# A change to a kernel

A Trainium2 kernel in raw Bass. Each change is traced through the code before it is run; then its result is given, and at the end why.

## The inputs

From the reference program:

~~~python
D_MODEL = 1024
BATCH = 1
SEQ = 256
DEPTH = 2
DEC_BATCH = 8
DEC_SEQ = 8
PAST_LEN = 2048
PAGE_SIZE = 128
N_META = 16
MIX_WIDTH = D_MODEL
POOL_WIDTH = MIX_WIDTH // 2
CONV_WIDTH = MIX_WIDTH - POOL_WIDTH
POOL_WINDOWS = (2, 4, 8, 16)
N_POOL_GROUPS = len(POOL_WINDOWS)
POOL_GROUP = POOL_WIDTH // N_POOL_GROUPS
POOL_BUF = max(POOL_WINDOWS) - 1
CONV_KERNEL = 31
CONV_BUF = CONV_KERNEL - 1
IN_COLS = POOL_WIDTH + 2 * CONV_WIDTH
D_FF = ((8 * D_MODEL // 3 + 255) // 256) * 256
N_EXPERTS = 8
TOP_K = 2
EXPERT_FF = 7 * D_MODEL // 2
N_DENSE = (DEPTH + 1) // 2
N_MOE = DEPTH // 2
RMS_EPS = 1e-6
LN_EPS = 1e-5
kernel_name = 'hybrid_pool_conformer_conv_decoder_step'
_drawn_inputs = setup_inputs
def setup_inputs(seed: int = 0) -> dict:
    key = jax.random.key(seed)
    ks = jax.random.split(key, 24)
    f32 = jnp.float32
    def nrm(k, shape, scale):
        return jax.random.normal(k, shape, f32) * scale
    return {
        'x_prompt': nrm(ks[0], (BATCH, SEQ, D_MODEL), 1.0),
        'x_sample': nrm(ks[1], (DEC_BATCH, DEC_SEQ, D_MODEL), 1.0),
        'state_pool': nrm(ks[2], (DEPTH, DEC_BATCH, POOL_BUF, POOL_WIDTH), 1.0),
        'state_conv': nrm(ks[3], (DEPTH, DEC_BATCH, CONV_BUF, CONV_WIDTH), 0.5),
        'meta_tokens': nrm(ks[4], (N_META, D_MODEL), 1.0),
        'norm1_g': 1.0 + nrm(ks[5], (DEPTH, D_MODEL), 0.02),
        'w_in': nrm(ks[6], (DEPTH, D_MODEL, IN_COLS), D_MODEL ** -0.5),
        'pool_w': nrm(ks[7], (DEPTH, N_POOL_GROUPS, POOL_GROUP, POOL_GROUP), POOL_GROUP ** -0.5),
        'pool_scale': 1.0 + nrm(ks[8], (DEPTH, POOL_WIDTH), 0.02),
        'conv_dw_w': nrm(ks[9], (DEPTH, CONV_KERNEL, CONV_WIDTH), CONV_KERNEL ** -0.5),
        'conv_dw_b': nrm(ks[10], (DEPTH, CONV_WIDTH), 0.02),
        'conv_ln_g': 1.0 + nrm(ks[11], (DEPTH, CONV_WIDTH), 0.02),
        'conv_ln_b': nrm(ks[12], (DEPTH, CONV_WIDTH), 0.02),
        'conv_pw_w': nrm(ks[13], (DEPTH, CONV_WIDTH, CONV_WIDTH), CONV_WIDTH ** -0.5),
        'w_out': nrm(ks[14], (DEPTH, MIX_WIDTH, D_MODEL), MIX_WIDTH ** -0.5),
        'norm2_g': 1.0 + nrm(ks[15], (DEPTH, D_MODEL), 0.02),
        'ffn_w_gate': nrm(ks[16], (N_DENSE, D_MODEL, D_FF), D_MODEL ** -0.5),
        'ffn_w_up': nrm(ks[17], (N_DENSE, D_MODEL, D_FF), D_MODEL ** -0.5),
        'ffn_w_down': nrm(ks[18], (N_DENSE, D_FF, D_MODEL), D_FF ** -0.5),
        'router_w': nrm(ks[19], (N_MOE, D_MODEL, N_EXPERTS), D_MODEL ** -0.5),
        'moe_w_gate': nrm(ks[20], (N_MOE, N_EXPERTS, D_MODEL, EXPERT_FF), D_MODEL ** -0.5),
        'moe_w_up': nrm(ks[21], (N_MOE, N_EXPERTS, D_MODEL, EXPERT_FF), D_MODEL ** -0.5),
        'moe_w_down': nrm(ks[22], (N_MOE, N_EXPERTS, EXPERT_FF, D_MODEL), EXPERT_FF ** -0.5),
        'final_norm_g': 1.0 + nrm(ks[23], (D_MODEL,), 0.02),
    }
def setup_inputs(seed=0):
    import zlib
    import numpy as np
    out = dict(_drawn_inputs(seed))
    spreads = {}
    factors = {}
    for name, (base, spread) in spreads.items():
        noise = np.random.default_rng([zlib.crc32(name.encode()), seed]).standard_normal(out[name].shape)
        drawn = base * np.exp(spread * noise) if base else spread * noise
        out[name] = jnp.asarray(drawn.astype(out[name].dtype))
    for name, factor in factors.items():
        out[name] = (out[name] * factor).astype(out[name].dtype)
    return out
~~~

## The kernel

This version passes the check below. Parts that the changes do not touch are left out, as marked.

~~~python
from contextlib import ExitStack
import concourse.bass as bass
from concourse import mybir
F32 = mybir.dt.float32
F32R = mybir.dt.float32r
I32 = mybir.dt.int32
# ... lines 7 to 12 stand in the diff
RAW = 6
SPLIT = 3
SLOT = 2048
RSQRT_SEED = float(0x5F3759DF)
def hybrid_trunk(nc, x_prompt, x_sample, state_pool, state_conv, meta_tokens, norm1_g, w_in, pool_w,
# ... lines 18 to 20 left out
    D = x_prompt.shape[2]
    SEQ, META = x_prompt.shape[1], meta_tokens.shape[0]
    DB, DS = x_sample.shape[0], x_sample.shape[1]
# ... lines 24 to 29 left out
    NE = router_w.shape[2]
    EF = moe_w_gate.shape[3]
    KD = D // P
    TP = META + SEQ
    T = TP + DB * DS
    TT = T // 3
# ... lines 36 to 40 left out
    PSEG, CSEG = PB + TP, CB + TP
    PS1, CS1 = PB + DS, CB + DS
    PEXT, CEXT = PSEG + DB * PS1, CSEG + DB * CS1
    HB = DB // 2
    WIN_ORDER = [2, 4, 3, 5, 1, 0]
    POOL_ORDER = (2, 3, 0, 1)
# ... lines 47 to 53 left out
    S_POOL_W, S_PW, S_OUT = S_LATE + 1, S_LATE + 2, S_LATE + 3
    MIX_SLOTS = 12 + N_DIAG
    DOWN_PARTS = [[6, 6, 5, 5], [6, 6, 5, 5], [8, 8, 6], [8, 8, 6]]
    FFN_BASE = MIX_SLOTS
    N_GU = 2 * (FF // 256)
    DOWN_BASE = FFN_BASE + N_GU
    MIX_BASE = [0, DOWN_BASE + sum(len(x) for x in DOWN_PARTS)]
    MOE_BASE = MIX_BASE[1] + MIX_SLOTS
# ... lines 62 to 74 stand in the diff
        for name in names:
            GROUP[name] = len(GROUP)
    plan(*[("x", k) for k in range(KD)], ("params",))
    for l in range(L):
# ... lines 79 to 88 left out
        plan(*[("state", l, i) for i in range(5)])
        if l == 0:
# ... lines 91 to 96 stand in the diff
        def sb(name, shape, dt=F32, at=ctx):
            return at.enter_context(nc.sbuf_tensor(name, shape, dt))
        raw = sb("raw", [P, RAW, SLOT])
        w_hi = sb("w_hi", [P, SPLIT, SLOT], F32R)
        w_lo = sb("w_lo", [P, SPLIT, SLOT], F32R)
        h = sb("h", [P, KD, T])
# ... lines 103 to 109 stand in the diff
        params = sb("params", [P, 64 + L * KC * TAPS])
        rw = sb("rw", [P, KD, NE])
        rwg = sb("rwg", [P, KD, NE])
        nt = sb("nt", [P, 3, 4])
# ... lines 114 to 153 left out
        moe = ctx
# ... lines 155 to 200 stand in the diff
        mm_done, evac = sem("mm_done"), sem("evac")
        consts = sem("consts")
        x_landed, par_landed, past_landed = sem("x_landed"), sem("par_landed"), sem("past_landed")
        x_hi_done, x_lo_done = sem("x_hi_done"), sem("x_lo_done")
        sq_ready, sums_done, sums_read = sem("sq_ready"), sem("sums_done"), sem("sums_read")
        ext_zero = sem("ext_zero")
        z_scaled, tanh_done, v_done = sem("z_scaled"), sem("tanh_done"), sem("v_done")
        pooled, pooled_hi, pooled_lo = sem("pooled"), sem("pooled_hi"), sem("pooled_lo")
# ... lines 209 to 212 left out
        diag_hi_done, diag_lo_done, factors_done = sem("diag_hi_done"), sem("diag_lo_done"), sem("factors_done")
        ln_centred, ln_sq = sem("ln_centred"), sem("ln_sq")
        ln_scaled, ln_act, ln_lo = sem("ln_scaled"), sem("ln_act"), sem("ln_lo")
        sq_pair, sq_sum = sem("sq_pair"), sem("sq_sum")
        packed = sem("packed")
        rw_landed, conv_step = sem("rw_landed"), sem("conv_step")
        gate_scaled, silu_done = sem("gate_scaled"), sem("silu_done")
        f_ready, f_hi_done, f_lo_done = sem("f_ready"), sem("f_hi_done"), sem("f_lo_done")
# ... lines 221 to 235 stand in the diff
            return GROUP[[("x", k), ("wout", 0, k), ("down", k)][i]] + 1
# ... lines 237 to 373 left out
        def split_hi_pass(act, p, i):
            n = MOE_BASE + i
            r, hi, _ = parts(n)
# ... lines 377 to 379 left out
        def split_lo_pass(dve, p, i):
            r, hi, lo = parts(MOE_BASE + i)
# ... lines 382 to 385 left out
        def _(sp):
            def reuse(n):
                sp.wait_ge(lo_done, n - RAW + 1)
            for t, r, m, name, row in PIECES:
                sp.dma_start(x_tok[r:r + m, t, :], SRC[name][row:row + m, :]).then_inc(x_landed, 16)
            for n, (src, nk, ncol) in enumerate(SLOTS):
                if is_diag(n):
                    continue
                if n >= RAW:
# ... lines 395 to 400 stand in the diff
                    todo += [(up_slot(j) + i, moe_w_up, i, j) for i in (0, 1)]
                    for jj in ([j - 1] if j else []) + ([j] if j == NJ - 1 else []):
                        todo += [(down_slot(jj) + i, moe_w_down, i, jj) for i in (0, 1)]
                    for i, w, half, jj in todo:
# ... lines 405 to 407 left out
                        if w is moe_w_down:
                            src = we[:, (4 * jj + 2 * half) * P:(4 * jj + 2 * half + 2) * P, :]
                            src = src.rearrange("a (k p) n -> p (a k) n", p=P)
                            dst = raw_slot(n).rearrange("p (k n) -> p k n", k=2)
                        else:
                            src = we[:, 4 * half * P:4 * (half + 1) * P, 512 * jj:512 * (jj + 1)]
# ... lines 414 to 419 stand in the diff
            n_over = sp.value_load(eids[0:1, 6:7], min_val=0, max_val=5)
            with sp.If(n_over > 0):
                with sp.Fori(0, n_over) as i:
# ... lines 423 to 428 stand in the diff
                    sp.wait_ge(fin_out, t + 1)
                    sp.dma_start(DST[name][row:row + m, :], yt[r:r + m, t, :]).then_inc(stored, 16)
                    n_out += 1
            sp.wait_ge(stored, 16 * n_out)
            sp.wait_ge(state_stored, 16 * 5 * L)
        @block.gpsimd
        def _(pool):
            step = [0]
            def link(ins):
                step[0] += 1
                ins.then_inc(pool_step, 1)
                pool.wait_ge(pool_step, step[0])
            link(nc.gpsimd.memset(ident[:], 0.0))
            link(nc.gpsimd.affine_select(out=ident[:], in_=ident[:], compare_op=ALU.not_equal, fill=1.0,
                                         base=0, pattern=[[-1, P]], channel_multiplier=1))
            link(nc.gpsimd.memset(ones[:], 1.0))
# ... lines 445 to 452 stand in the diff
                link(nc.gpsimd.memset(inv_cnt[:, t:t + 1], 1.0 / (t + 1)))
            nc.gpsimd.sem_inc(consts, 1)
# ... lines 455 to 477 left out
            def mixer_layer(l):
# ... lines 479 to 538 left out
                for i, (dst, rows) in enumerate(state_dsts(l)):
                    pool.wait_ge(evac, GROUP[("state", l, i)] + 1)
                    pool.dma_start(dst, state_io[0:rows, i, :]).then_inc(state_stored, 16)
# ... lines 542 to 544 left out
            def fold(x, out):
                n = 2 * NE
                while n > 2:
# ... lines 548 to 553 stand in the diff
            link(nc.gpsimd.tensor_tensor(n_chunks[:], over[:, 0, :], over[:, 1, :], ALU.add))
            link(nc.gpsimd.memset(key[:, 0, 0:1], 0.0))
            for e in range(1, NE):
                link(nc.gpsimd.tensor_tensor(key[:, 0, e:e + 1], key[:, 0, e - 1:e], n_chunks[:, e - 1:e], ALU.add))
            link(nc.gpsimd.tensor_copy(key_sum[:], key[:, 0, NE - 1:NE]))
            link(nc.gpsimd.tensor_scalar(key[:, 1, :], key[:, 0, :], 2.0, None, ALU.add))
            link(nc.gpsimd.tensor_scalar(key[:, 0, :], key[:, 0, :], 1.0, None, ALU.add))
            link(nc.gpsimd.tensor_tensor(key[:], key[:], over[:], ALU.mult))
            flat = key[:].rearrange("p c e -> p (c e)")
            for i in range(6):
# ... lines 564 to 584 stand in the diff
                while at[0] <= min(n, MOE_BASE - 1):
# ... lines 586 to 593 left out
        def split_hi_gu(act, i, s):
            r, hi, _ = parts(FFN_BASE + s)
# ... lines 596 to 598 left out
        def split_lo_gu(dve, i, s):
            r, hi, lo = parts(FFN_BASE + s)
# ... lines 601 to 603 left out
        def _(act):
# ... lines 605 to 712 left out
            for i, (_, rows) in enumerate(state_dsts(1)):
                q = GROUP[("state", 1, i)]
                act.wait_ge(mm_done, q + 1)
                nc.scalar.activation(state_io[0:rows, i, :], ps[0:rows, q % MM_BANKS, :], ACT.Copy).then_inc(evac, 1)
# ... lines 717 to 723 stand in the diff
                act.wait_ge(gather_done, p * 2 + 2)
# ... lines 725 to 737 stand in the diff
                        c = p * NJ + j
                        if i == gate_slot(j) + 1:
# ... lines 740 to 751 stand in the diff
                    if i == 0:
# ... lines 753 to 757 left out
            act.wait_ge(extra_done, 1)
            n_over = act.value_load(eids[0:1, 6:7], min_val=0, max_val=5)
            with act.If(n_over > 0):
                with act.Fori(0, n_over) as i:
# ... lines 762 to 770 stand in the diff
            step = [0]
            def link(ins):
                step[0] += 1
                ins.then_inc(dve_step, 1)
                dve.wait_ge(dve_step, step[0])
# ... lines 776 to 1044 left out
            def over_experts(ap):
                return ap.unsqueeze(2).broadcast_to([TT, 3, NE])
# ... lines 1047 to 1059 left out
            nc.vector.tensor_tensor(gt[:, :, 0], top[:, :, 1], top[:, :, 0], ALU.subtract).then_inc(gap_done, 1)
            for t in range(3):
# ... lines 1062 to 1127 stand in the diff
                dve.wait_ge(t_done, c + 1)
                nc.vector.tensor_tensor(act_f[:], act_s[:], U_, ALU.mult).then_inc(e_f, 1)
            def expert_pass(p):
# ... lines 1131 to 1159 stand in the diff
                    else:
# ... lines 1161 to 1174 stand in the diff
                nc.vector.scalar_tensor_tensor(yt[:, t, :], yt[:, t, :], nt[0:TT, t, 1:2], gb[:, 1, :], ALU.mult, ALU.mult
                                               ).then_inc(fin_out, 1)
        @block.tensor
        def _(pe):
# ... lines 1179 to 1185 left out
            def mm3(out, a_hi, a_lo, b_hi, b_lo, start, stop):
                nc.tensor.matmul(out, a_hi, b_hi, start=start, stop=False)
                nc.tensor.matmul(out, a_hi, b_lo, start=False, stop=False)
                return nc.tensor.matmul(out, a_lo, b_hi, start=False, stop=stop)
            def dense_slot(n, ncol):
                size = slot_size(n)
                _, hi, lo = parts(n, size)
# ... lines 1193 to 1383 left out
            for c, ks in enumerate(DOWN_PARTS):
                outs = [group(("down", 2 * c + i)) for i in (0, 1)]
                k0 = 0
                for part, nk in enumerate(ks):
                    split_ready(n)
                    hi, lo = dense_slot(n, 256)
                    pe.wait_ge(f_lo_done, min(k0 + nk, NFT))
                    for i in (0, 1):
                        for k in range(nk):
                            cols = slice(P * i, P * (i + 1))
# ... lines 1394 to 1402 left out
            pe.wait_ge(hot_done, 1)
            for t in range(3):
                for u in range(t + 1):
                    nc.tensor.matmul(ps[0:TT, 7, NE * t:NE * (t + 1)], (before if u == t else ones)[0:TT, 0:TT],
                                     hot[:, u, :], start=(u == 0), stop=(u == t))
            for u in range(3):
# ... lines 1409 to 1433 stand in the diff
                        pe.wait_ge(lo_done, p * ES + (MOE_BASE + i + 1))
                        _, hi, lo = (x.rearrange("p (k n) -> p k n", k=4) for x in parts(MOE_BASE + i))
                        for k in range(4):
# ... lines 1437 to 1446 stand in the diff
                        _, hi, lo = (x.rearrange("p (k n) -> p k n", k=2) for x in parts(MOE_BASE + i))
                        for k in range(2):
# ... lines 1449 to 1457 stand in the diff
                    pe.wait_ge(e_silu, c + 1)
                    hidden(j, gate_slot(j), G_, g_done)
                    pe.wait_ge(e_f, c + 1)
# ... lines 1461 to 1486 stand in the diff
                expert_pass(p)
            pe.wait_ge(extra_done, 1)
            n_over = pe.value_load(eids[0:1, 6:7], min_val=0, max_val=5)
            with pe.If(n_over > 0):
# ... lines 1491 to 1497 stand in the diff
def kernel(**inputs):
# ... lines 1499 to 1518 left out
~~~

## The check

Each version is built for the chip and then run in the instruction-level simulator with its race detector on. The run must end, and the outputs must be finite and agree with the reference within bounds. A version can fail by a data race, a semaphore race, a deadlock, NaN or inf, wrong values, a read of memory that it has not written, or a refusal by the build. The simulator fills memory that was never written with NaN and refuses most reads of bytes that still belong to an earlier tile. The race detector takes semaphore waits and drains, with what follows from them, as order. Queue order serves between TensorE's matmuls and transposes, except in the row-tile case below; on another engine it does not order a compute instruction's write after an earlier compute instruction's read, whatever the distance. It also counts as data races, when nothing orders them, two engines on one PSUM bank and 32-partition quadrant, reads included; two matmuls from different row tiles of one tiling mode into one bank and quadrant; and two Pool instructions in which different Q7 cores both read or both write the same 16 partitions, the cores being counted from each operand's start partition. A wait on an engine's compute instruction covers its earlier compute instructions. Most reads of SBUF or PSUM bytes last written under another tensor's name are refused, padding included.

## Change 1, to the kernel above

~~~diff
--- before.py
+++ after.py
@@ -7,6 +7,7 @@
 U32 = mybir.dt.uint32
 ALU = mybir.AluOpType
 ACT = mybir.ActivationFunctionType
+AX = mybir.AxisListType
 ds = bass.ds
 P = 128
 MM_BANKS = 6
@@ -62,13 +63,15 @@
     NJ = EF // 512
     ES = 6 * NJ
     assert ES % RAW == 0
-    NSEL = NE + 6
+    CHUNKS = NE + 6
     def gate_slot(j):
         return 0 if j == 0 else 6 * j - 2
     def up_slot(j):
         return gate_slot(j) + 2
     def down_slot(j):
         return 6 * j + 8 if j < NJ - 1 else 6 * j + 4
+    def turn_slot(j):
+        return gate_slot(1) if j == 0 else down_slot(j - 1)
     HALF_DONE = (5, KD - 1)
     GROUP = {}
     def plan(*names):
@@ -91,6 +94,10 @@
             plan(*[("gu", u, i) for u in range(FF // 256) for i in range(4)])
             plan(*[("down", m) for m in range(KD)])
     N_GROUPS = len(GROUP)
+    xg = nc.dram_tensor("xg", (CHUNKS * P, D), F32, kind="Internal").ap()
+    obuf = nc.dram_tensor("obuf", ((CHUNKS + 1) * P, D), F32, kind="Internal").ap()
+    xg_chunks = xg.rearrange("(c p) d -> c p d", p=P)
+    obuf_chunks = obuf.rearrange("(c p) d -> c p d", p=P)
     with ExitStack() as ctx:
         def sem(name):
             return ctx.enter_context(nc.semaphore(name))
@@ -103,7 +110,8 @@
         ident = sb("ident", [P, P])
         ones = sb("ones", [P, P])
         before = sb("before", [P, P])
-        iota_slot = sb("iota_slot", [P, P])
+        earlier_e = sb("earlier_e", [P, NE, NE])
+        extra_base = sb("extra_base", [P, NE])
         iota_e = sb("iota_e", [P, NE])
         inv_cnt = sb("inv_cnt", [P, 16])
         state_io = sb("state_io", [DB * PB, 5, 512])
@@ -155,46 +163,48 @@
         gb = sb("gb", [TT, 2, D], F32, moe)
         yt = sb("yt", [TT, 3, D], F32, moe)
         hn = sb("hn", [TT, 3, D], F32, moe)
-        hn_hi = sb("hn_hi", [TT, 3, D], F32R, moe)
-        hn_lo = sb("hn_lo", [TT, 3, D], F32R, moe)
+        og = sb("og", [TT, 2, 3, D], F32, moe)
         xg_hi = sb("xg_hi", [P, KD, P], F32R, moe)
         xg_lo = sb("xg_lo", [P, KD, P], F32R, moe)
         act_s = sb("act_s", [P, 512], F32, moe)
         act_f = sb("act_f", [P, 512], F32, moe)
-        ft_hi = sb("ft_hi", [P, 4, P], F32R, moe)
-        ft_lo = sb("ft_lo", [P, 4, P], F32R, moe)
-        o_hi = sb("o_hi", [P, D], F32R, moe)
-        o_lo = sb("o_lo", [P, D], F32R, moe)
-        sel = sb("sel", [TT, 3, P], F32R, moe)
-        sel_t = sb("sel_t", [P, T], F32R, moe)
-        slot_gate = sb("slot_gate", [P, 1], F32, moe)
+        ft_hi = sb("ft_hi", [P, 2, 4, P], F32R, moe)
+        ft_lo = sb("ft_lo", [P, 2, 4, P], F32R, moe)
+        o = sb("o", [P, D], F32, moe)
+        xs = sb("xs", [P, D], F32, moe)
         lg = sb("lg", [TT, 3, NE], F32, moe)
         top = sb("top", [TT, 3, 8], F32, moe)
         top_i = sb("top_i", [TT, 3, 8], U32, moe)
         top_f = sb("top_f", [TT, 3, 2], F32, moe)
         gt = sb("gt", [TT, 3, 4], F32, moe)
-        hot1 = sb("hot1", [TT, 3, NE], F32, moe)
-        hot2 = sb("hot2", [TT, 3, NE], F32, moe)
+        hot2 = sb("hot2", [TT, 3, 2, NE], F32, moe)
         hot = sb("hot", [TT, 3, NE], F32, moe)
-        gates = sb("gates", [TT, 3, 2, NE], F32, moe)
-        posm = sb("posm", [TT, 3, NE], F32, moe)
-        posc = sb("posc", [TT, 3, 2, NE], F32, moe)
-        POS = sb("POS", [TT, 3, NSEL], F32, moe)
-        GT = sb("GT", [TT, 3, NSEL], F32, moe)
+        prod = sb("prod", [TT, 3, 2, NE], F32, moe)
+        rank = sb("rank", [TT, 3, 2], F32, moe)
+        jump = sb("jump", [TT, 3, 2], F32, moe)
+        row = sb("row", [TT, 3, 2], F32, moe)
+        row_i = sb("row_i", [TT, 3, 2], I32, moe)
+        lower = sb("lower", [TT, 2, 3], F32, moe)
+        part_gate = sb("part_gate", [TT, 2, 3], F32, moe)
+        out_row = sb("out_row", [TT, 2, 3], F32, moe)
+        out_row_i = sb("out_row_i", [TT, 2, 3], I32, moe)
+        out_gate = sb("out_gate", [TT, 2, 3], F32, moe)
         cnt = sb("cnt", [P, NE], F32, moe)
+        extra = sb("extra", [P, NE], F32, moe)
+        before_e = sb("before_e", [P, NE, NE], F32, moe)
+        key_e = sb("key_e", [P, NE], F32, moe)
         over = sb("over", [P, 2, NE], F32, moe)
         n_chunks = sb("n_chunks", [P, NE], F32, moe)
         key = sb("key", [P, 2, NE], F32, moe)
         pick = sb("pick", [P, 6, 2 * NE], F32, moe)
-        prod = sb("prod", [P, 6, 2 * NE], F32, moe)
+        pick_e = sb("pick_e", [P, 6, 2 * NE], F32, moe)
         key_sum = sb("key_sum", [P, 1], F32, moe)
-        prod3 = sb("prod3", [TT, 3, 2 * NE], F32, moe)
         eids_f = sb("eids_f", [P, 8], F32, moe)
         table_load = sb("table_load", [1, 1], F32, moe)
         eids = sb("eids", [P, 8], I32, moe)
         ps = ctx.enter_context(nc.psum_tensor("ps", [P, 8, 512], F32))
         SUM_BANK, TOKEN_SUMS = ps[:, 6, 0:T], ps[0:TT, 7, 0:3]
-        G_, U_, T_, X0, X1, X2 = (ps[:, i, :] for i in (0, 1, 2, 5, 6, 7))
+        G_, U_, T_, X0, X1 = (ps[:, i, :] for i in (0, 1, 2, 5, 6))
         D_ = ps[:, 3:5, :]
         landed = [sem(f"landed{i}") for i in range(RAW)]
         hi_done, lo_done, w_used = sem("hi_done"), sem("lo_done"), sem("w_used")
@@ -221,15 +231,20 @@
         state_stored = sem("state_stored")
         gb_landed, hn_sq = sem("gb_landed"), sem("hn_sq")
         rwg_done, logits_done, hot_done, ranks_done = sem("rwg_done"), sem("logits_done"), sem("hot_done"), sem("ranks_done")
-        gap_done, exp_done, hn_done, hn_hi_done, hn_lo_done = (sem(n) for n in ("gap_done", "exp_done", "hn_done", "hn_hi_done", "hn_lo_done"))
+        gap_done, exp_done, hn_done, hn_scaled = (sem(n) for n in ("gap_done", "exp_done", "hn_done", "hn_scaled"))
         tok_rstd = sem("tok_rstd")
         routed, extra_done = sem("routed"), sem("extra_done")
         top_done, route_step = sem("top_done"), sem("route_step")
-        sel_ready, gather_done, xg_hi_done, xg_lo_done = (sem(n) for n in ("sel_ready", "gather_done", "xg_hi_done", "xg_lo_done"))
+        filled, rows_done, x_sent, x_first, x_in = (
+            sem(n) for n in ("filled", "rows_done", "x_sent", "x_first", "x_in"))
+        gather_done, xg_hi_done, xg_lo_done = (sem(n) for n in ("gather_done", "xg_hi_done", "xg_lo_done"))
         g_done, u_done, e_silu, e_f, t_done, ft_hi_done, ft_lo_done, d_done = (
             sem(n) for n in ("g_done", "u_done", "e_silu", "e_f", "t_done", "ft_hi_done", "ft_lo_done", "d_done"))
-        o_hi_done, o_lo_done, comb_done, comb_read = (sem(n) for n in ("o_hi_done", "o_lo_done", "comb_done", "comb_read"))
-        selt_done, selt_read = sem("selt_done"), sem("selt_read")
+        o_done, o_stored, o_early = sem("o_done"), sem("o_stored"), sem("o_early")
+        o_last = [sem(f"o_last{i}") for i in (0, 1)]
+        o_last_stored, og_early = sem("o_last_stored"), sem("og_early")
+        og_late = [sem(f"og_late{t}") for t in range(3)]
+        out_rows_done, y_added = sem("out_rows_done"), sem("y_added")
         fin_sq, fin_out, stored = sem("fin_sq"), sem("fin_out"), sem("stored")
         dve_step, act_step, pool_step = sem("dve_step"), sem("act_step"), sem("pool_step")
         def h_group(i, k):
@@ -395,6 +410,11 @@
                     reuse(n)
                 dst = raw[:, n % RAW, 0:nk * ncol].rearrange("p (k n) -> p k n", k=nk)
                 sp.dma_start(dst, src).then_inc(landed[n % RAW], 16)
+                if FFN_BASE + RAW <= n <= FFN_BASE + RAW + CHUNKS:
+                    c = n - FFN_BASE - RAW
+                    for dst in ([xg_chunks[c]] if c < CHUNKS else []) + [obuf_chunks[c]]:
+                        sp.dma_start(dst.rearrange("p (k n) -> p k n", k=KD),
+                                     ones[:].unsqueeze(1).broadcast_to([P, KD, P])).then_inc(filled, 16)
             def load_expert(p, e):
                 for j in range(NJ):
                     todo = [(gate_slot(j) + i, moe_w_gate, i, j) for i in (0, 1)]
@@ -414,6 +434,15 @@
                             src = src.rearrange("a (k p) n -> p (a k) n", p=P)
                             dst = raw_slot(n).rearrange("p (k n) -> p k n", k=4)
                         sp.dma_start(dst, src).then_inc(landed[n % RAW], 16)
+                        if i == gate_slot(2):
+                            sp.wait_ge(gather_done, p * 2 + 2)
+                            sp.dma_start(xs[:], xg_chunks[ds(p + 1, 1)].rearrange("a p d -> p (a d)")
+                                         ).then_inc(x_in, 16)
+                        if i == gate_slot(3):
+                            sp.wait_ge(o_done, p * 2 + 2)
+                            sp.dma_start(obuf_chunks[ds(p, 1)].rearrange("a p d -> p (a d)"), o[:]
+                                         ).then_inc(o_stored, 16)
+            sp.wait_ge(filled, 16 * (2 * CHUNKS + 1))
             with sp.Fori(0, NE) as p:
                 load_expert(p, p)
             sp.wait_ge(extra_done, 1)
@@ -423,6 +452,14 @@
                     e = sp.value_load(eids[0:1, ds(i, 1)], min_val=0, max_val=NE - 1)
                     load_expert(i + NE, e)
                 sp.nop()
+            n_pass = n_over + NE
+            sp.wait_ge(o_stored, n_pass * 16 + 16)
+            sp.sem_inc(o_early, 1)
+            last_chunk = obuf_chunks[ds(n_pass, 1)].rearrange("a p d -> p (a d)")
+            for i in (0, 1):
+                sp.wait_ge(o_last[i], 1)
+                sp.dma_start(last_chunk[:, 512 * i:512 * (i + 1)], o[:, 512 * i:512 * (i + 1)]
+                             ).then_inc(o_last_stored, 16)
             n_out = 0
             for t, r, m, name, row in PIECES:
                 if name != "meta":
@@ -445,8 +482,11 @@
             link(nc.gpsimd.memset(before[:], 0.0))
             link(nc.gpsimd.affine_select(out=before[:], in_=before[:], compare_op=ALU.is_ge, fill=1.0,
                                          base=0, pattern=[[-1, P]], channel_multiplier=1))
-            link(nc.gpsimd.iota(iota_slot[:], pattern=[[1, P]], base=0, channel_multiplier=0,
+            link(nc.gpsimd.iota(extra_base[:], pattern=[[-P, NE]], base=P * (NE - 1), channel_multiplier=0,
                                 allow_small_or_imprecise_dtypes=True))
+            link(nc.gpsimd.memset(earlier_e[:], 1.0))
+            link(nc.gpsimd.affine_select(out=earlier_e[:], in_=earlier_e[:], compare_op=ALU.is_ge, fill=0.0,
+                                         base=-1, pattern=[[1, NE], [-1, NE]], channel_multiplier=0))
             link(nc.gpsimd.iota(iota_e[:], pattern=[[1, NE]], base=0, channel_multiplier=0,
                                 allow_small_or_imprecise_dtypes=True))
             for t in range(16):
@@ -548,6 +588,16 @@
                     n //= 2
                     link(nc.gpsimd.tensor_tensor(x[:, :, 0:n], x[:, :, 0:n], x[:, :, n:2 * n], ALU.add))
                 link(nc.gpsimd.tensor_tensor(out, x[:, :, 0], x[:, :, 1], ALU.add))
+            pool.wait_ge(filled, 16 * (2 * CHUNKS + 1))
+            pool.wait_ge(hn_scaled, 3)
+            pool.wait_ge(rows_done, 1)
+            for t in range(3):
+                for k in (0, 1):
+                    nc.gpsimd.indirect_dma_start(
+                        out=xg, out_offset=bass.IndirectOffsetOnAxis(ap=row_i[:, t, k:k + 1], axis=0),
+                        in_=hn[:, t, :], in_offset=None).then_inc(x_sent, 16)
+            pool.wait_ge(x_sent, 16 * 6)
+            pool.dma_start(xs[:], xg_chunks[0]).then_inc(x_first, 16)
             pool.wait_ge(routed, 1)
             for c in (0, 1):
                 link(nc.gpsimd.tensor_scalar(over[:, c, :], cnt[:], float(P * (c + 1)), None, ALU.is_gt))
@@ -564,21 +614,23 @@
                 link(nc.gpsimd.tensor_scalar(pick[:, i, :], flat, float(i + 1), None, ALU.is_equal))
             for i in range(6):
                 for c in (0, 1):
-                    link(nc.gpsimd.tensor_tensor(prod[:, i, NE * c:NE * (c + 1)], pick[:, i, NE * c:NE * (c + 1)],
+                    link(nc.gpsimd.tensor_tensor(pick_e[:, i, NE * c:NE * (c + 1)], pick[:, i, NE * c:NE * (c + 1)],
                                                  iota_e[:], ALU.mult))
-            fold(prod, eids_f[:, 0:6])
+            fold(pick_e, eids_f[:, 0:6])
             link(nc.gpsimd.tensor_tensor(eids_f[:, 6:7], key_sum[:], n_chunks[:, NE - 1:NE], ALU.add))
             link(nc.gpsimd.tensor_copy(eids[:, 0:7], eids_f[:, 0:7]))
-            for c in (0, 1):
-                link(nc.gpsimd.tensor_scalar(posc[:, :, c, :], posm[:], 1.0 - P * (c + 1), None, ALU.add))
-            for i in range(6):
-                for src, dst in ((posc, POS), (gates, GT)):
-                    for t in range(3):
-                        link(nc.gpsimd.tensor_tensor(prod3[:, t, :], src[:, t].rearrange("p c e -> p (c e)"),
-                                                     pick[0:TT, i, :], ALU.mult))
-                    fold(prod3, dst[:, :, NE + i])
-            link(nc.gpsimd.tensor_scalar(POS[:, :, NE:NSEL], POS[:, :, NE:NSEL], -1.0, None, ALU.add))
             pool.sem_inc(extra_done, 1)
+            def gather_outputs(i, t, done):
+                nc.gpsimd.indirect_dma_start(
+                    out=og[:, i, t, :], out_offset=None, in_=obuf,
+                    in_offset=bass.IndirectOffsetOnAxis(ap=out_row_i[:, i, t:t + 1], axis=0)).then_inc(done, 16)
+            pool.wait_ge(out_rows_done, 1)
+            pool.wait_ge(o_early, 1)
+            for t in range(3):
+                gather_outputs(0, t, og_early)
+            pool.wait_ge(o_last_stored, 32)
+            for t in range(3):
+                gather_outputs(1, t, og_late[t])
         def splitter(eng, split):
             at = [0]
             def to(n):
@@ -717,7 +769,7 @@
             act.wait_ge(tok_rstd, 1)
             for t in range(3):
                 act.wait_ge(hn_done, t + 1)
-                nc.scalar.activation(hn_hi[:, t, :], hn[:, t, :], ACT.Copy, scale=nt[0:TT, t, 1:2]).then_inc(hn_hi_done, 1)
+                nc.scalar.activation(hn[:, t, :], hn[:, t, :], ACT.Copy, scale=nt[0:TT, t, 1:2]).then_inc(hn_scaled, 1)
             act.wait_ge(gap_done, 1)
             nc.scalar.activation(gt[:, :, 1], gt[:, :, 0], ACT.Exp).then_inc(exp_done, 1)
             def gathered_hi(p):
@@ -725,13 +777,11 @@
                 for i, x in enumerate((X0, X1)):
                     nc.scalar.activation(xg_hi[:, 4 * i:4 * i + 4, :], x.rearrange("p (k s) -> p k s", k=4), ACT.Copy
                                          ).then_inc(xg_hi_done, 1)
-            def out_hi(p):
+            def out_copy(p):
                 act.wait_ge(d_done, p + 1)
-                act.wait_ge(selt_read, p * 2 + 2)
-                act.wait_ge(comb_read, p * 6 + 1)
+                act.wait_ge(o_stored, p * 16 + 16)
                 for i in (0, 1):
-                    nc.scalar.activation(o_hi[:, 512 * i:512 * (i + 1)], D_[:, i, :], ACT.Copy, scale=slot_gate[:, 0:1]
-                                         ).then_inc(o_hi_done, 1)
+                    nc.scalar.activation(o[:, 512 * i:512 * (i + 1)], D_[:, i, :], ACT.Copy).then_inc(o_done, 1)
             def expert_pass(p):
                 def after(i):
                     for j in range(NJ):
@@ -740,12 +790,12 @@
                             act.wait_ge(g_done, c + 1)
                             act.wait_ge(e_f, c + 1)
                             nc.scalar.activation(act_s[:], G_, ACT.Silu).then_inc(e_silu, 1)
-                        if i == (up_slot(0) + 1 if j == 0 else down_slot(j - 1) + 1):
+                        if i == turn_slot(j):
                             act.wait_ge(t_done, c + 2)
-                            nc.scalar.activation(ft_hi[:], T_.rearrange("p (k s) -> p k s", k=4), ACT.Copy
+                            nc.scalar.activation(ft_hi[:, j % 2], T_.rearrange("p (k s) -> p k s", k=4), ACT.Copy
                                                  ).then_inc(ft_hi_done, 1)
                     if i == 0:
-                        out_hi(p)
+                        out_copy(p)
                 nc.scalar.activation(table_load[:], ones[0:1, 0:1], ACT.Silu)
                 for i in range(ES):
                     split_hi_pass(act, p, i)
@@ -762,9 +812,11 @@
                     expert_pass(i + NE)
                 act.nop()
             n_pass = n_over + NE
-            out_hi(n_pass)
+            act.wait_ge(d_done, n_pass + 1)
+            act.wait_ge(o_early, 1)
+            nc.scalar.activation(o[:, 0:512], D_[:, 0, :], ACT.Copy).then_inc(o_last[0], 1)
             token_squares([(t, i) for t in range(3) for i in (0, 1)],
-                          lambda t, i: act.wait_ge(comb_read, n_pass * 6 + (2 * t + i + 2)), fin_sq)
+                          lambda t, i: act.wait_ge(y_added, 2 * t + i + 4), fin_sq)
         @block.vector
         def _(dve):
             split_to, split_at = splitter(dve, split_lo_dense)
@@ -1062,66 +1114,58 @@
                 nc.vector.max_index(out=top_i[:, t, :], in_max=top[:, t, :], in_values=lg[:, t, :]).then_inc(top_done, 1)
             dve.wait_ge(top_done, 5)
             link(nc.vector.tensor_copy(top_f[:], top_i[:, :, 0:2]))
-            experts = iota_e[0:TT].unsqueeze(1).broadcast_to([TT, 3, NE])
-            link(nc.vector.tensor_tensor(hot1[:], experts, over_experts(top_f[:, :, 0]), ALU.is_equal))
-            link(nc.vector.tensor_tensor(hot2[:], experts, over_experts(top_f[:, :, 1]), ALU.is_equal))
-            nc.vector.tensor_tensor(hot[:], hot1[:], hot2[:], ALU.add).then_inc(hot_done, 1)
+            link(nc.vector.tensor_tensor(hot2[:].rearrange("p t k e -> p (t k) e"),
+                                         iota_e[0:TT].unsqueeze(1).broadcast_to([TT, 6, NE]),
+                                         top_f[:].rearrange("p t k -> p (t k)").unsqueeze(2).broadcast_to([TT, 6, NE]),
+                                         ALU.is_equal))
+            nc.vector.tensor_tensor(hot[:], hot2[:, :, 0, :], hot2[:, :, 1, :], ALU.add).then_inc(hot_done, 1)
             dve.wait_ge(hot_done, 1)
             made(("state", 1, 4))
-            def hn_low(t):
-                dve.wait_ge(hn_hi_done, t + 1)
-                nc.vector.scalar_tensor_tensor(hn_lo[:, t, :], hn[:, t, :], nt[0:TT, t, 1:2], hn_hi[:, t, :].bitcast(F32),
-                                               ALU.mult, ALU.subtract).then_inc(hn_lo_done, 1)
-            hn_low(0)
-            hn_low(1)
+            def pick_expert(out, values):
+                link(nc.vector.tensor_tensor(prod[:], hot2[:], values, ALU.mult))
+                link(nc.vector.tensor_reduce(out[:].rearrange("p t k -> p (t k)"),
+                                             prod[:].rearrange("p t k e -> p (t k) e"), AX.X, ALU.add))
             dve.wait_ge(ranks_done, 1)
-            link(nc.vector.scalar_tensor_tensor(posm[:].rearrange("p t e -> p (t e)"), ps[0:TT, 7, 0:3 * NE], 1.0,
-                                                hot[:].rearrange("p t e -> p (t e)"), ALU.add, ALU.mult))
-            link(nc.vector.tensor_scalar(posm[:], posm[:], -1.0, None, ALU.add))
-            link(nc.vector.tensor_copy(POS[:, :, 0:NE], posm[:]))
-            def select(p):
-                for t in range(3):
-                    nc.vector.tensor_scalar(sel[:, t, :], iota_slot[0:TT, :], POS[:, t, ds(p, 1)], None, ALU.is_equal
-                                            ).then_inc(sel_ready, 1)
-            select(0)
-            hn_low(2)
+            pick_expert(rank, ps[0:TT, 7, 0:3 * NE].rearrange("p (t e) -> p t e", t=3).unsqueeze(2)
+                        .broadcast_to([TT, 3, 2, NE]))
+            link(nc.vector.tensor_copy(cnt[:], ps[:, 7, 3 * NE:4 * NE]))
+            link(nc.vector.tensor_scalar(extra[:], cnt[:], float(P), None, ALU.is_gt))
+            link(nc.vector.scalar_tensor_tensor(extra[:], cnt[:], float(2 * P), extra[:], ALU.is_gt, ALU.add))
+            link(nc.vector.tensor_tensor(before_e[:], extra[:].unsqueeze(1).broadcast_to([P, NE, NE]), earlier_e[:],
+                                         ALU.mult))
+            link(nc.vector.tensor_reduce(key_e[:], before_e[:], AX.X, ALU.add))
+            link(nc.vector.scalar_tensor_tensor(key_e[:], key_e[:], float(P), extra_base[:], ALU.mult, ALU.add))
+            pick_expert(jump, key_e[0:TT].unsqueeze(1).unsqueeze(1).broadcast_to([TT, 3, 2, NE]))
+            link(nc.vector.scalar_tensor_tensor(jump[:], rank[:], P - 0.5, jump[:], ALU.is_gt, ALU.mult))
+            link(nc.vector.scalar_tensor_tensor(row[:], top_f[:], float(P), rank[:], ALU.mult, ALU.add))
+            link(nc.vector.tensor_tensor(row[:], row[:], jump[:], ALU.add))
+            nc.vector.tensor_copy(row_i[:], row[:]).then_inc(rows_done, 1)
             dve.wait_ge(evac, N_GROUPS)
-            nc.vector.memset(sel_t[:].bitcast(F32), 0.0).then_inc(route_step, 1)
-            nc.vector.memset(slot_gate[:], 0.0).then_inc(route_step, 1)
             nc.vector.memset(D_, 0.0).then_inc(route_step, 1)
+            dve.wait_ge(route_step, 1)
+            dve.sem_inc(routed, 1)
+            dve.sem_inc(d_done, 1)
+            dve.sem_inc(o_stored, 16)
+            for s in (e_silu, e_f, t_done, ft_lo_done):
+                dve.sem_inc(s, 1)
             dve.wait_ge(exp_done, 1)
             link(nc.vector.tensor_scalar(gt[:, :, 2], gt[:, :, 1], 1.0, None, ALU.add))
             link(nc.vector.reciprocal(gt[:, :, 2], gt[:, :, 2]))
             link(nc.vector.tensor_tensor(gt[:, :, 3], gt[:, :, 1], gt[:, :, 2], ALU.mult))
-            link(nc.vector.tensor_tensor(gates[:, :, 0, :], hot1[:], over_experts(gt[:, :, 2]), ALU.mult))
-            link(nc.vector.tensor_tensor(gates[:, :, 1, :], hot2[:], over_experts(gt[:, :, 3]), ALU.mult))
-            link(nc.vector.tensor_tensor(gates[:, :, 0, :], gates[:, :, 0, :], gates[:, :, 1, :], ALU.add))
-            nc.vector.tensor_copy(gates[:, :, 1, :], gates[:, :, 0, :]).then_inc(route_step, 1)
-            nc.vector.tensor_copy(GT[:, :, 0:NE], gates[:, :, 0, :]).then_inc(route_step, 1)
-            nc.vector.tensor_copy(cnt[:], ps[:, 7, 3 * NE:4 * NE]).then_inc(route_step, 1)
-            dve.wait_ge(route_step, 6)
-            dve.sem_inc(routed, 1)
-            dve.sem_inc(selt_read, 2)
-            dve.sem_inc(d_done, 1)
-            for s in (e_silu, e_f, t_done, ft_lo_done, comb_read):
-                dve.sem_inc(s, 1)
+            link(nc.vector.tensor_tensor(lower[:, 0, :], row[:, :, 0], row[:, :, 1], ALU.is_lt))
+            link(nc.vector.tensor_tensor(lower[:, 1, :], row[:, :, 0], row[:, :, 1], ALU.is_ge))
+            for i, pick_row in enumerate((ALU.min, ALU.max)):
+                link(nc.vector.tensor_tensor(out_row[:, i, :], row[:, :, 0], row[:, :, 1], pick_row))
+                link(nc.vector.tensor_tensor(out_gate[:, i, :], lower[:, i, :], gt[:, :, 2], ALU.mult))
+                link(nc.vector.tensor_tensor(part_gate[:, i, :], lower[:, 1 - i, :], gt[:, :, 3], ALU.mult))
+            link(nc.vector.tensor_tensor(out_gate[:], out_gate[:], part_gate[:], ALU.add))
+            link(nc.vector.tensor_scalar(out_row[:], out_row[:], float(P), None, ALU.add))
+            nc.vector.tensor_copy(out_row_i[:], out_row[:]).then_inc(out_rows_done, 1)
             def gathered_lo(p):
                 for i, x in enumerate((X0, X1)):
                     dve.wait_ge(xg_hi_done, p * 2 + (i + 1))
                     nc.vector.tensor_tensor(xg_lo[:, 4 * i:4 * i + 4, :], x.rearrange("p (k s) -> p k s", k=4),
                                             xg_hi[:, 4 * i:4 * i + 4, :].bitcast(F32), ALU.subtract).then_inc(xg_lo_done, 1)
-            def out_lo(p):
-                for i in (0, 1):
-                    dve.wait_ge(o_hi_done, p * 2 + (i + 1))
-                    cols = slice(512 * i, 512 * (i + 1))
-                    nc.vector.scalar_tensor_tensor(o_lo[:, cols], D_[:, i, :], slot_gate[:, 0:1],
-                                                   o_hi[:, cols].bitcast(F32), ALU.mult, ALU.subtract).then_inc(o_lo_done, 1)
-            def add_outputs(p, parts_):
-                for i in parts_:
-                    t, half = divmod(i, 2)
-                    dve.wait_ge(comb_done, p * 6 + (i + 1))
-                    cols = yt[:, t, 512 * half:512 * (half + 1)]
-                    nc.vector.tensor_tensor(cols, cols, (X0, X1, X2)[i % 3][0:TT, :], ALU.add).then_inc(comb_read, 1)
             def hidden(c):
                 dve.wait_ge(u_done, c + 1)
                 dve.wait_ge(e_silu, c + 2)
@@ -1131,29 +1175,13 @@
                 def after(i):
                     for j in range(NJ):
                         c = p * NJ + j
-                        if i == up_slot(j) + 1 and j:
+                        if i == up_slot(j) + 1:
                             hidden(c)
-                        if i == (up_slot(0) + 1 if j == 0 else down_slot(j - 1) + 1):
+                        if i == turn_slot(j):
                             dve.wait_ge(ft_hi_done, c + 1)
-                            nc.vector.tensor_tensor(ft_lo[:], T_.rearrange("p (k s) -> p k s", k=4),
-                                                    ft_hi[:].bitcast(F32), ALU.subtract).then_inc(ft_lo_done, 1)
-                    if i == 0:
-                        out_lo(p)
-                    for q in range(3):
-                        if i == up_slot(0) + 1 + q:
-                            add_outputs(p, [q])
-                        if i == down_slot(0) + 1 + q:
-                            add_outputs(p, [3 + q])
-                    if i == gate_slot(4) + 1:
-                        dve.wait_ge(selt_done, p + 1)
-                        nc.vector.tensor_copy(sel_t[:], X0[:, 0:T]).then_inc(selt_read, 1)
-                        nc.vector.tensor_copy(slot_gate[:], X1[:, 0:1]).then_inc(selt_read, 1)
-                    if i == gate_slot(4) + 1:
-                        dve.wait_ge(extra_done, 1)
-                        select(p + 1)
+                            nc.vector.tensor_tensor(ft_lo[:, j % 2], T_.rearrange("p (k s) -> p k s", k=4),
+                                                    ft_hi[:, j % 2].bitcast(F32), ALU.subtract).then_inc(ft_lo_done, 1)
                 for i in range(ES):
-                    if i == up_slot(0) + 3:
-                        hidden(p * NJ)
                     split_lo_pass(dve, p, i)
                     if i == 0:
                         gathered_lo(p)
@@ -1161,14 +1189,26 @@
                         after(i - 2)
             with dve.Fori(0, NE) as p:
                 expert_pass(p)
+            dve.wait_ge(extra_done, 1)
             n_over = dve.value_load(eids[0:1, 6:7], min_val=0, max_val=5)
             with dve.If(n_over > 0):
                 with dve.Fori(0, n_over) as i:
                     expert_pass(i + NE)
                 dve.nop()
             n_pass = n_over + NE
-            out_lo(n_pass)
-            add_outputs(n_pass, range(6))
+            dve.wait_ge(og_early, 48)
+            for t in range(3):
+                nc.vector.scalar_tensor_tensor(yt[:, t, :], og[:, 0, t, :], out_gate[:, 0, t:t + 1], yt[:, t, :],
+                                               ALU.mult, ALU.add).then_inc(y_added, 1)
+            dve.wait_ge(d_done, n_pass + 1)
+            nc.vector.tensor_copy(o[:, 512:1024], D_[:, 1, :]).then_inc(o_last[1], 1)
+            dve.wait_ge(y_added, 3)
+            for t in range(3):
+                dve.wait_ge(og_late[t], 16)
+                for half in (0, 1):
+                    cols = slice(512 * half, 512 * (half + 1))
+                    nc.vector.scalar_tensor_tensor(yt[:, t, cols], og[:, 1, t, cols], out_gate[:, 1, t:t + 1],
+                                                   yt[:, t, cols], ALU.mult, ALU.add).then_inc(y_added, 1)
             dve.wait_ge(fin_sq, 6)
             rstd_tokens()
             for t in range(3):
@@ -1409,25 +1449,17 @@
                 ins = nc.tensor.matmul(ps[:, 7, 3 * NE:4 * NE], ones[0:TT, :], hot[:, u, :], start=(u == 0), stop=(u == 2))
             ins.then_inc(ranks_done, 1)
             def gather(p, half):
-                pe.wait_ge(sel_ready, p * 3 + 3)
                 for m in range(4 * half, 4 * half + 4):
-                    for t in range(3):
-                        for src in (hn_hi, hn_lo):
-                            ins = nc.tensor.matmul((X0, X1)[half][:, P * (m % 4):P * (m % 4 + 1)],
-                                                   src[:, t, P * m:P * (m + 1)], sel[:, t, :],
-                                                   start=(t == 0 and src is hn_hi), stop=(t == 2 and src is hn_lo))
+                    ins = nc.tensor.transpose((X0, X1)[half][:, P * (m % 4):P * (m % 4 + 1)], xs[:, P * m:P * (m + 1)],
+                                              ident[:])
                 ins.then_inc(gather_done, 1)
-            def combine(p, outputs):
-                pe.wait_ge(o_lo_done, p * 2 + 2)
-                pe.wait_ge(selt_read, p * 2 + 2)
-                for i in outputs:
-                    t, half = divmod(i, 2)
-                    pe.wait_ge(comb_read, p * 6 + max(i - 1, 1))
-                    for o in (o_hi, o_lo):
-                        ins = nc.tensor.matmul((X0, X1, X2)[i % 3][0:TT, :], sel_t[:, TT * t:TT * (t + 1)],
-                                               o[:, 512 * half:512 * (half + 1)], start=(o is o_hi), stop=(o is o_lo))
-                    ins.then_inc(comb_done, 1)
             def expert_pass(p):
+                def turn(j):
+                    pe.wait_ge(e_f, p * NJ + (j + 2))
+                    pe.wait_ge(ft_lo_done, p * NJ + (j + 1))
+                    for k in range(4):
+                        ins = nc.tensor.transpose(T_[:, P * k:P * (k + 1)], act_f[:, P * k:P * (k + 1)], ident[:])
+                    ins.then_inc(t_done, 1)
                 def hidden(j, slot0, out, done):
                     for half in (0, 1):
                         i = slot0 + half
@@ -1437,10 +1469,12 @@
                             kk = 4 * half + k
                             ins = mm3(out, xg_hi[:, kk, :], xg_lo[:, kk, :], hi[:, k, :], lo[:, k, :], kk == 0, kk == 7)
                         ins.then_inc(done if half else w_used, 1)
+                        if i == turn_slot(0):
+                            turn(0)
                 def down(j):
                     pe.wait_ge(ft_lo_done, p * NJ + (j + 2))
                     if j == 0:
-                        pe.wait_ge(o_lo_done, p * 2 + 2)
+                        pe.wait_ge(o_done, p * 2 + 2)
                     for half in (0, 1):
                         i = down_slot(j) + half
                         pe.wait_ge(lo_done, p * ES + (MOE_BASE + i + 1))
@@ -1449,9 +1483,11 @@
                             for d in (0, 1):
                                 cols = slice(512 * d, 512 * (d + 1))
                                 kk = 2 * half + k
-                                ins = mm3(D_[:, d, :], ft_hi[:, kk, :], ft_lo[:, kk, :], hi[:, k, cols], lo[:, k, cols],
+                                ins = mm3(D_[:, d, :], ft_hi[:, j % 2, kk, :], ft_lo[:, j % 2, kk, :], hi[:, k, cols], lo[:, k, cols],
                                           j == 0 and kk == 0, j == NJ - 1 and kk == 3)
                         ins.then_inc(d_done if j == NJ - 1 and half else w_used, 1)
+                        if j < NJ - 1 and half == 0:
+                            turn(j + 1)
                 pe.wait_ge(xg_lo_done, p * 2 + 2)
                 for j in range(NJ):
                     c = p * NJ + j
@@ -1461,26 +1497,11 @@
                     hidden(j, up_slot(j), U_, u_done)
                     if j:
                         down(j - 1)
-                    if j < 2:
-                        combine(p, range(3 * j, 3 * j + 3))
-                    pe.wait_ge(e_f, c + 2)
-                    pe.wait_ge(ft_lo_done, c + 1)
-                    for k in range(4):
-                        ins = nc.tensor.transpose(T_[:, P * k:P * (k + 1)], act_f[:, P * k:P * (k + 1)], ident[:])
-                    ins.then_inc(t_done, 1)
-                    if j == 3:
-                        pe.wait_ge(comb_read, p * 6 + 7)
-                        for t in range(3):
-                            nc.tensor.transpose(X0[:, TT * t:TT * (t + 1)], sel[:, t, :].bitcast(F32), ident[0:TT, 0:TT])
-                        for t in range(3):
-                            ins = nc.tensor.matmul(X1[:, 0:1], sel[:, t, :].bitcast(F32), GT[:, t, ds(p, 1)],
-                                                   start=(t == 0), stop=(t == 2))
-                        ins.then_inc(selt_done, 1)
-                    if j >= NJ - 2:
-                        pe.wait_ge(selt_read, p * 2 + 4)
-                        gather(p + 1, j - (NJ - 2))
+                pe.wait_ge(x_in, p * 16 + 16)
+                gather(p + 1, 0)
+                gather(p + 1, 1)
                 down(NJ - 1)
-            pe.wait_ge(hn_lo_done, 3)
+            pe.wait_ge(x_first, 16)
             gather(0, 0)
             gather(0, 1)
             with pe.Fori(0, NE) as p:
@@ -1491,7 +1512,6 @@
                 with pe.Fori(0, n_over) as i:
                     expert_pass(i + NE)
                 pe.nop()
-            combine(n_over + NE, range(6))
 _INS = ['x_prompt', 'x_sample', 'state_pool', 'state_conv', 'meta_tokens', 'norm1_g', 'w_in', 'pool_w', 'pool_scale',
         'conv_dw_w', 'conv_dw_b', 'conv_ln_g', 'conv_ln_b', 'conv_pw_w', 'w_out', 'norm2_g', 'ffn_w_gate', 'ffn_w_up',
         'ffn_w_down', 'router_w', 'moe_w_gate', 'moe_w_up', 'moe_w_down', 'final_norm_g']
~~~

### Trace

1. Hunks in order.
 - Constants: `AX` added, `CHUNKS` = 14, `turn_slot`; DRAM `xg` (14 chunks) and `obuf` (15).
 - SBUF: `hn_hi/lo`, `o_hi/lo`, `sel`, `sel_t`, `POS`, `GT` go; `og`, `o`, `xs`, row and gate tiles come; `ft_hi/lo` get two halves; X2 (bank 7) goes.
 - Semaphores: `filled`, `rows_done`, `x_*`, `o_*`, `og_*`, `out_rows_done`, `y_added`.
 - SP: fills, `xs` loads, `o` stores, last chunk.
 - Pool: `extra_base`, `earlier_e`, scatters, gathers.
 - ACT: `hn` scaled in place, `out_copy`, `ft_hi` at `turn_slot`.
 - DVE: row arithmetic, output rows and gates, `hidden` and `ft_lo` moved, final weighted adds.
 - PE: transposes replace selection matmuls; `turn` moves; `combine` goes.

2. Numbers: T = 336, TT = 112, NJ = 7, ES = 42. Gate slots are 0, 4, 10, 16, 22, 28, 34; up slots 2, 6, 12, 18, 24, 30, 36; down slots 8, 14, 20, 26, 32, 38, 40. `turn_slot` gives 4, 8, 14, 20, 26, 32, 38.

3. Fills. FF = 2816, so 22 gate/up slots exist, and `FFN_BASE + RAW` to `FFN_BASE + RAW + CHUNKS` (offsets 6 to 20) lie among them. There are 14 + 15 = 29 DMAs, equal to `16 * (2 * CHUNKS + 1)`. SP and Pool both wait for that total before later writes. `ones` is set once by Pool at the start; the link from `consts` to SP's `reuse` wait passes through omitted lines.

4. Row arithmetic. `before[p,c]` is 1 for c > p, so rank is zero based. A rank of 128 or more needs row (8+k)·128 + rank − 128. The code adds 128(7−e) + 128k to 128e + rank, which is the same. `earlier_e` keeps e−e'−1 ≥ 0, so k counts extra chunks of earlier experts, in Pool's `key` order. From `rank` to `row`, every DVE producer is wrapped in `link`. The rank product has one PSUM input, the other being `hot2` in SBUF. Values are small integers, exact in fp32.

5. Scatter. Does it read unscaled `hn`? Pool waits `hn_scaled` 3 and `rows_done` 1. Six DMAs share `x_sent`, but the only wait is for all 96. Target rows are distinct by expert and rank, so the writes do not overlap in bytes. `x_first` follows. SP's first `xs` reload waits `gather_done` 2, hence PE's `x_first` wait, hence all scatters: ordered.

6. `xs` per pass. At slot 10 of pass p SP waits `gather_done` 2p+2, meaning gather(p) has finished, and loads chunk p+1. PE waits `x_in` 16p+16 before gather(p+1). The largest p+1 is 13, within 14 chunks. X0 and X1 are free, since PE waited `xg_lo_done` 2p+2 at the pass start; the following `xg_hi` write waits for gathers issued after every matmul reading it, and the Trainium skill's TensorE page says MATMULs complete in program order.

7. First gather into banks 5 and 6: with `hn_lo_done` and `sel_ready` gone, is bank 5 evacuated? The chain is `x_first`, then `hn_scaled`, whose ACT instructions come after the printed layer-1 state evacuations, and `rows_done`, after DVE's `made(("state", 1, 4))`. The first G_ write is guarded by `pe.wait_ge(e_silu, c + 1)`, seeded after `evac` reached `N_GROUPS`.

8. Could the moved turns deadlock? DVE runs `after(i - 2)` following split i, so `hidden(0)` comes after lo 5, which needs hi 5. ACT blocks for `ft_hi(0)` in `after(4)`. The lag on ACT is in omitted lines. In the old code ACT blocked in `after(3)` while DVE needed lo 4 before its `hidden(0)`; that ran, so ACT's lag is at least one slot. One slot gives hi 5 before `after(4)`. PE uses slot 4, then `turn(0)` waits `e_f`, supplied by DVE. Slot 5's split storage needs slot 2, already consumed. No cycle.

9. Middle trip j = 1: down(0) at slot 8 needs `ft_lo(0)`, made at DVE i = 6. `turn(1)` after slot 8 needs `e_f(1)`, made at i = 9, whose storage needs slot 6 released. `ft_lo(1)` comes at i = 10 and down(1) is slot 14. Last: `turn(6)` follows slot 38, `e_f(6)` comes at i = 39, `ft_lo(6)` at i = 40, and down(6) is slots 40 and 41. The largest DVE `after` argument is 39, covering 38.

10. Buffer halves. `ft_hi[j % 2]` is overwritten after turn(j), which follows down(j−2) on PE. Across passes j = 6 and j = 0 both use half 0; the next turn(0) is issued after down(6), and the ACT write waits `t_done`. T_ reuse waits `ft_lo_done`, and `ft_lo` itself waits `ft_hi_done`, so both readers have finished. `act_f` is rewritten only after `t_done` c+1.

11. Output staging. `out_copy(p)` waits `d_done` p+1 and `o_stored` 16p+16 with a seed of 16. SP then stores chunk p, holding pass p−1. Can a DMA meet the seeded wait instead? The first store waits `o_done` 2, which follows the seed. PE down(0) waits `o_done` 2p+2 before overwriting D_. Output rows add P, matching the shift.

12. Tail. `o_early` requires 16·n_pass+16, so every chunk below n_pass is stored. The early gather uses the smaller row; a token's rows belong to different experts, so the smaller chunk is never the last: its shifted index is at most n_pass−1. The concurrent last store touches chunk n_pass only. Whether the detector takes an indirect access as actual rows is not stated; by bytes there is no overlap. ACT's write of `o` waits `o_early`; DVE's waits `og_early`, behind it. D_ halves are separate banks.

13. Final adds. Early adds raise `y_added` to 3, late ones to 9; the ACT wait 2t+i+4 is exact. The larger row's gate is `lower[1]*gt2 + lower[0]*gt3`, correct, and the smaller one mirrors it. `og_late[t]` is one semaphore per DMA.

14. Space: `og` replaces `hn_hi/lo` (24 KiB each way), `o` and `xs` replace `o_hi/lo`; the extra `ft` halves add 4 KiB, against roughly 3 KiB removed with `sel` and `sel_t`. Growth is small and the total cannot be formed.

15. Weighing: no printed line leaves a fault. The riskiest access is the early gather of `obuf` beside the last-chunk store, closed by `ALU.min` selecting an earlier chunk and by the `o_stored` wait before `o_early`. The forecast is a pass, with residual doubt over indirect accesses in the detector.

Verdict before the run: it passes the check (chance of passing: 84 in 100).

### Result

The version passed the check. It also gave the right result on a Trainium2 chip.

## Why change 1 passed

A near version failed with a data race:

~~~text
RaceCondition: Single-core race (core 0)
READ(eids) without proper synchronization with prior op WRITE(eids) which is Pool instruction #230, but this READ is only synchronized with Pool instructions through #179.
Prior Instruction I-1375 :  PL TensorCopy wait:S[pool_step]>=180 out=[dt.int32@eids_set:[[8, 128], [1, 7]]] in=[dt.float32@eids_f_set:[[8, 128], [1, 7]]]  update:S[pool_step]++1
Current Instruction I-4593 : DVE TensorLoad out=[R[DVE_tmp_load_eids_4592]] in=[dt.int32@eids_set+6:[[8, 1], [1, 1]]] 
~~~

From that version to this one:

~~~diff
--- before.py
+++ after.py
@@ -1190,4 +1190,5 @@
             with dve.Fori(0, NE) as p:
                 expert_pass(p)
+            dve.wait_ge(extra_done, 1)
             n_over = dve.value_load(eids[0:1, 6:7], min_val=0, max_val=5)
             with dve.If(n_over > 0):
~~~

DVE reads the extra-pass count with `n_over = dve.value_load(eids[0:1, 6:7], min_val=0, max_val=5)`. Pool writes it with `link(nc.gpsimd.tensor_copy(eids[:, 0:7], eids_f[:, 0:7]))` and then does `pool.sem_inc(extra_done, 1)`; `link` waits for that copy first.

In the kernel before the change, DVE's order came from `dve.wait_ge(extra_done, 1)` just before `select(p + 1)` inside every pass. The change deletes the selection block, and that wait with it. The version that passes puts `dve.wait_ge(extra_done, 1)` directly before the load. SP, ACT and PE have their own such waits before theirs.

The near version lacks only that added line. Its message names the pair: Pool TensorCopy, instruction #230, writing `eids`, and DVE TensorLoad I-4593 reading `eids_set+6`, ordered only after Pool instructions through #179. Which wait supplies #179 is not stated. The rule comes from the message and the check: without a wait chain from the write, a cross-engine read is a race, even after eight expert passes. The architecture page agrees that engines synchronize only through semaphores. Whether the near version reads a stale count on a chip was not run.

The trace in hindsight. The forecast was right, but no step decided the real risk. Step 1 lists "`hidden` and `ft_lo` moved" and never lists the DVE wait on `extra_done` that left with `select(p + 1)`; no later step checks DVE's read of `eids`. Step 15 therefore names a different access as the riskiest.

The recounts hold: 29 fills, rows 896 + 128k + rank on both sides, final `y_added` 9, `og` 24 KiB.

Steps 3 and 8 rest partly on left-out lines, the `consts` order and ACT's lag. The pass settles step 8's possible cycle, step 12's doubt over indirect accesses in the detector, and step 14's open space total.

To carry over. When a change deletes a block that contains a semaphore wait, list every later read on that engine which relied on the wait, register loads such as `value_load` included, and find the line that now orders each one.
